# A change to a kernel

A Trainium2 kernel in raw Bass. Each change is traced through the code before it is run; then its result is given, and at the end why.

## The inputs

From the reference program:

~~~python
D_MODEL = 1024
BATCH = 1
SEQ = 256
DEPTH = 1
DEC_BATCH = 8
DEC_SEQ = 4
PAST_LEN = 2048
PAGE_SIZE = 128
D_MIX = D_MODEL
S5_WIDTH = D_MIX // 4
S5_GROUP = 16
S5_GROUPS = S5_WIDTH // S5_GROUP
S5_STATE = 64
RG_WIDTH = D_MIX // 4
RG_BLOCKS = 8
RG_BLOCK = RG_WIDTH // RG_BLOCKS
RG_CONV = 4
RG_C = 8.0
ML_WIDTH = D_MIX // 2
ML_HEADS = 4
ML_DK = ML_WIDTH // ML_HEADS
ML_DV = ML_WIDTH // ML_HEADS
ML_CHUNK = 64
N_EXPERTS = 32
TOP_K = 4
D_FF = D_MODEL
SWIGLU_LIMIT = 7.0
SWIGLU_ALPHA = 1.702
MOE_BLOCK = 128
EPS = 1e-5
IN_SIZES = (S5_WIDTH, RG_WIDTH, RG_WIDTH, ML_WIDTH, ML_WIDTH, ML_WIDTH, ML_WIDTH, ML_HEADS, ML_HEADS)
N_IN = sum(IN_SIZES)
IN_SPLITS = tuple(int(s) for s in np.cumsum(IN_SIZES)[:-1])
kernel_name = "hybrid_s5_rglru_mlstm_moe_step"
F32 = jnp.float32
~~~

The reference program's inputs, by name, type and shape:

~~~text
x_prompt: float32 [1, 256, 1024]
x_sample: float32 [8, 4, 1024]
state_s5_re: float32 [1, 8, 16, 64]
state_s5_im: float32 [1, 8, 16, 64]
state_rg_h: float32 [1, 8, 256]
state_rg_conv: float32 [1, 8, 3, 256]
state_ml_c: float32 [1, 8, 4, 128, 128]
state_ml_n: float32 [1, 8, 4, 128]
state_ml_m: float32 [1, 8, 4]
norm1_g: float32 [1, 1024]
w_in: float32 [1, 1024, 2824]
s5_lambda_re: float32 [1, 16, 64]
s5_lambda_im: float32 [1, 16, 64]
s5_log_step: float32 [1, 16]
s5_b_re: float32 [1, 16, 64, 16]
s5_b_im: float32 [1, 16, 64, 16]
s5_c_re: float32 [1, 16, 16, 64]
s5_c_im: float32 [1, 16, 16, 64]
s5_d: float32 [1, 256]
s5_glu_w: float32 [1, 256, 256]
s5_glu_b: float32 [1, 256]
rg_conv_w: float32 [1, 4, 256]
rg_conv_b: float32 [1, 256]
rg_wa: float32 [1, 8, 32, 32]
rg_ba: float32 [1, 256]
rg_wx: float32 [1, 8, 32, 32]
rg_bx: float32 [1, 256]
rg_lambda: float32 [1, 256]
ml_gate_bias: float32 [1, 8]
ml_norm_g: float32 [1, 512]
w_out: float32 [1, 1024, 1024]
norm2_g: float32 [1, 1024]
router_w: float32 [1, 1024, 32]
router_b: float32 [1, 32]
exp_w1: float32 [1, 32, 1024, 2048]
exp_b1: float32 [1, 32, 2048]
exp_w2: float32 [1, 32, 1024, 1024]
exp_b2: float32 [1, 32, 1024]
final_norm_g: float32 [1024]
~~~

## The kernel

This version passes the check below. Parts that the changes do not touch are left out, as marked.

~~~python
from contextlib import ExitStack
import math
import concourse.bass as bass
from concourse import mybir
ALU = mybir.AluOpType
ACT = mybir.ActivationFunctionType
AX = mybir.AxisListType
F32 = mybir.dt.float32
BF16 = mybir.dt.bfloat16
I32 = mybir.dt.int32
U32 = mybir.dt.uint32
D = 1024
KD = D // 128
TP, NB, NT = 256, 8, 4
TS = NB * NT
T = TP + TS
TILES = [(0, 128), (128, 128), (256, 32)]
# ... lines 18 to 21 left out
NE, TOPK, FF = 32, 4, 1024
NPAIR = NE // 2
SLOTS = 64
# ... lines 25 to 83 left out
        for _ in range(_times):
# ... lines 85 to 87 left out
def spread(v, axis, n):
    shape = list(v.shape)
    shape[axis] = n
    return v.broadcast_to(shape)
def build_program(nc, a, o):
    ctx = ExitStack()
    with ctx:
        def sb(name, shape, dt=F32):
            return ctx.enter_context(nc.sbuf_tensor(name, shape, dt))
        ring_a = sb("ring_a", [128, 6 * CH + 2 * H * NB])
        ring = ring_a[:, H * NB:H * NB + 6 * CH].rearrange("p (s n) -> p s n", s=6)
        xn = sb("xn", [128, 3, D])
        x1 = sb("x1", [128, 3, D])
        bsplit = sb("bsplit", [128, 3 * D], BF16)
        ident = sb("ident", [128, 128])
# ... lines 103 to 105 left out
        iota_s = sb("iota_s", [128, SLOTS])
# ... lines 107 to 109 left out
        st2 = sb("st2", [128, 16])
        psum = ctx.enter_context(nc.psum_tensor("psum", [128, 8, 512], F32))
# ... lines 112 to 123 left out
        def ms(name, shape, dt=F32):
            return mx.enter_context(nc.sbuf_tensor(name, shape, dt))
# ... lines 126 to 193 left out
        gact, sg1, uact = (carve(rb, [128, 2, 512]) for _ in range(3))
        g2b, gfb = sb("g2b", [128, D]), sb("gfb", [128, D])
        lg = sb("lg", [128, 3, NE])
        top = sb("top", [128, 3, 8])
        topi = sb("topi", [128, 3, 8], U32)
        topf = sb("topf", [128, 3, 8])
        gk = sb("gk", [128, 3, 8])
        msk, gts, tmp3 = sb("msk", [128, 3, NE]), sb("gts", [128, 3, NE]), sb("tmp3", [128, 3, NE])
        mskb = sb("mskb", [128, 3, NE], BF16)
# ... lines 203 to 212 stand in the diff
        def sem(name):
            if name not in sems:
                sems[name] = ctx.enter_context(nc.semaphore(name))
            return sems[name]
# ... lines 217 to 238 left out
        def vec(name, k=None):
            r, n = VEC[name]
            return vecs[:, r:r + n] if k is None else vecs[:, r + k:r + k + 1]
        ctx.enter_context(nc.allow_non_contiguous_dma(reason="a few rows of single values"))
        block = ctx.enter_context(nc.Block())
        def w_in_cols(c0_, n):
            return a["w_in"][0][:, c0_:c0_ + n].rearrange("(k p) n -> p k n", p=128)
# ... lines 246 to 256 stand in the diff
        VECTORS += [(name, a[name][0].rearrange("(j g) p -> j (g p)", g=2)) for name in ("s5_lambda_re", "s5_lambda_im")]
        def load_vector(eng, name, src):
            r, n = VEC[name]
# ... lines 260 to 284 stand in the diff
            for name, src in VECTORS[4:]:
                load_vector(sp, name, src)
            for c in range(6):
                if c == 1:
                    for x, name in enumerate(("s5_b_re", "s5_b_im")):
                        for gg in range(2):
                            sp.dma_start(b_in[64 * gg:64 * gg + 64, x], a[name][0].rearrange("(j g) p c -> g p j c", g=2)[gg]).then_inc(sem("b_loaded"), 16)
                    for gg in range(2):
                        sp.dma_start(sm[64 * gg:64 * gg + 64, 0, :], spread(a["s5_log_step"][0:1].rearrange("l (j g) -> l g j", g=2)[:, gg, :], 0, 64)).then_inc(sem("step_loaded"), 16)
# ... lines 294 to 315 left out
            sp.wait_ge(*at("w_in_used", 5))
            for h in range(H):
# ... lines 318 to 324 stand in the diff
                    sp.wait_ge(*at("s5_used", J5))
                sp.dma_start(slot_view(2 + n, 512), a["w_out"][0][:, n * 512:(n + 1) * 512].rearrange(
# ... lines 327 to 333 left out
            for x in range(2):
                src = stage[:, 5 + x, :]
                sp.dma_start(o[2 + x][0, 0].rearrange("(j g) p -> j (g p)", g=2), src[0:J5, :]).then_inc(sem("stored"), 16)
# ... lines 337 to 346 stand in the diff
            sp.wait_ge(*at("bias_ready", 1))
            sp.dma_start(x1[:, 0:2, :], a["x_prompt"][0].rearrange("(i p) n -> p i n", p=128)).then_inc(sem("x1_loaded"), 16)
            sp.dma_start(x1[0:TS, 2, :], a["x_sample"].rearrange("b t n -> (b t) n")).then_inc(sem("x1_loaded"), 16)
# ... lines 350 to 354 left out
            sp.dma_start(g2b[:], spread(a["norm2_g"][0:1, :], 0, 128)).then_inc(sem("router_loaded"), 16)
            sp.dma_start(rw[:], a["router_w"][0].rearrange("(k p) e -> p k e", p=128)).then_inc(sem("router_loaded"), 16)
            sp.dma_start(rbias[:], spread(a["router_b"][0:1, :], 0, 128)).then_inc(sem("router_loaded"), 16)
# ... lines 358 to 390 stand in the diff
            sp.wait_ge(sem("y_final"), 3)
            sp.dma_start(o[1].rearrange("b t n -> (b t) n"), x1[0:TS, 2, :]).then_inc(sem("stored"), 16)
            sp.wait_ge(sem("stored"), stored + 48)
        @block.gpsimd
        def _(pool):
# ... lines 396 to 414 left out
            for c in (0, 256):
                po(g.affine_select(out=causal[:, c:c + 128], in_=causal[:, c:c + 128], compare_op=ALU.is_ge, fill=0.0,
                                   base=0, pattern=[[1, 128]], channel_multiplier=-1))
            po(g.affine_select(out=causal[:, 384:416], in_=causal[:, 384:416], compare_op=ALU.is_ge, fill=0.0,
                               base=0, pattern=[[1, TS]], channel_multiplier=-1))
# ... lines 420 to 445 left out
            def bias_rest(part, step):
                pool.wait_ge(*at("bias_rounded", 3 * part + step + 1))
# ... lines 448 to 529 left out
        def _(act):
# ... lines 531 to 546 left out
            act.wait_ge(sem("step_loaded"), 32)
# ... lines 548 to 566 left out
            def bias_round(part, step):
# ... lines 568 to 572 left out
                last = part == 1 and step == 2
# ... lines 574 to 657 left out
            A(stage[0:9, 1:3, :], bank("rgT")[0:9, 0:256].rearrange("p (x n) -> p x n", x=2), ACT.Copy).then_inc(says_now("rg_staged"), 1)
            A(stage[0:27, 3:5, :], bank("rgT")[0:27, 256:512].rearrange("p (x n) -> p x n", x=2), ACT.Copy).then_inc(says_now("rg_staged"), 1)
            act.wait_ge(*at("rg_staged", 2))
            act.sem_inc(drained[FILLS["rgT"][0]], 1)
            await_fill(act, "s5T")
            A(stage[0:72, 5:7, :], bank("s5T")[0:72, 0:256].rearrange("p (x n) -> p x n", x=2), ACT.Copy).then_inc(says_now("s5_staged"), 1)
            act.wait_ge(*at("s5_staged", 1))
            act.sem_inc(drained[FILLS["s5T"][0]], 1)
            for i, (t0, n) in enumerate(TILES):
                if i == 2:
                    bias_round(1, 0)
                    for hh in range(2):
                        await_fill(act, f"cp{hh}")
                        A(cP[:, 2 * hh:2 * hh + 2, :], bank(f"cp{hh}")[:, 0:258].rearrange("p (h v) -> p h v", h=2), ACT.Copy).then_inc(drained[FILLS[f"cp{hh}"][0]], 1)
# ... lines 672 to 683 left out
            for x in range(2):
                await_fill(act, f"glu{x}")
                A(ri[:, x, :], bank(f"glu{x}")[:, 0:T], ACT.Sigmoid, bias=vec("s5_glu_b", x)).then_inc(drained[FILLS[f"glu{x}"][0]], 1)
# ... lines 687 to 689 left out
            for hh in range(2):
                A(nbuf[:, 32 + 2 * hh:34 + 2 * hh], cP[:, 2 * hh:2 * hh + 2, 128], ACT.Copy).then_inc(says_now("c_prompt"), 1)
            bias_round(1, 1)
            for h in range(H):
                await_fill(act, f"yT{h}")
                A(hT[:, 4 + h, :], bank(f"yT{h}")[:, 0:T], ACT.Copy, scale=vec("ml_norm_g", h)).then_inc(drained[FILLS[f"yT{h}"][0]], 1)
            bias_round(1, 2)
            await_fill(act, "nT")
            A(stage[0:36, 0, :], bank("nT")[0:36, 0:128], ACT.Copy).then_inc(says_now("n_staged"), 1)
            act.wait_ge(*at("n_staged", 1))
            act.sem_inc(drained[FILLS["nT"][0]], 1)
            for m, i in enumerate((0, 2, 1)):
                t0, n = TILES[i]
                act.wait_ge(*at("x1_added", m + 1))
                A(gfb[0:n, :], x1[0:n, i, :], ACT.Square, accum_out=st2[0:n, i:i + 1]).then_inc(says_now("ms2_ready"), 1)
                act.wait_ge(*at("ms2_ready", m + 1))
                A(st2[0:n, 4 + i:5 + i], st2[0:n, i:i + 1], ACT.Sqrt, scale=1.0 / D, bias=st2[0:n, 12:13]).then_inc(says_now("root2_ready"), 1)
                for hf in range(2):
                    name = f"h2T{2 * i + hf}"
                    copy_out(name, h2T[:, 4 * hf:4 * hf + 4, t0:t0 + n],
# ... lines 710 to 752 stand in the diff
                A(xn[0:n, i, :], x1[0:n, i, :], ACT.Square, accum_out=st2[0:n, i:i + 1]).then_inc(sem("ms3_ready"), 1)
                act.wait_ge(sem("ms3_ready"), i + 1)
                A(st2[0:n, 4 + i:5 + i], st2[0:n, i:i + 1], ACT.Sqrt, scale=1.0 / D, bias=st2[0:n, 12:13]).then_inc(sem("root3_ready"), 1)
        @block.vector
        def _(dve):
            n_self = [0]
            V = nc.vector
            def dv(ins, s=None, value=None):
                if s is None:
                    n_self[0] += 1
                    ins.then_inc(sem("dve_self"), 1)
                    dve.wait_ge(sem("dve_self"), n_self[0])
                else:
                    ins.then_inc(s, 1)
# ... lines 767 to 770 left out
            def says(ins, name, n):
                ins.then_inc(says_now(name), 1)
                dve.wait_ge(*at(name, n))
            TT, TSC, STT = V.tensor_tensor, V.tensor_scalar, V.scalar_tensor_tensor
# ... lines 775 to 793 left out
            for k in range(6):
                i, hf = k // 2, k % 2
                t0, n = TILES[i]
                await_fill(dve, f"hT{k}")
                drains(TT(hT[:, 4 * hf:4 * hf + 4, t0:t0 + n], bank(f"hT{k}").rearrange("p (k n) -> p k n", k=4)[:, :, 0:n],
# ... lines 799 to 1082 left out
            def weighted_half(i, c):
                n, cols = TILES[i][1], slice(512 * c, 512 * c + 512)
                TT(xn[0:n, i, cols], x1[0:n, i, cols], g2b[0:n, cols], ALU.mult).then_inc(says_now("x2_ready"), 1)
            def scale_rows(m, i):
# ... lines 1087 to 1089 left out
                for hf in range(2):
                    await_fill(dve, f"h2T{2 * i + hf}")
                dv(TSC(xn[0:n, i, :], xn[0:n, i, :], rs, None, ALU.mult))
            for m, i in enumerate((0, 2, 1)):
                t0, n = TILES[i]
                if i < 2:
                    for c in range(2):
# ... lines 1097 to 1100 left out
                        if c == 1:
                            dve.sem_inc(says_now("x1_added"), 1)
# ... lines 1103 to 1106 left out
                else:
                    await_fill(dve, "wo2")
                    for c in range(4):
                        xs = x1[0:n, i, 256 * c:256 * c + 256]
                        ins_ = TT(xs, xs, bank("wo2")[n * c:n * c + n, 0:256], ALU.add)
                        drains(ins_, "wo2") if c == 3 else dv(ins_)
                    dve.sem_inc(says_now("x1_added"), 1)
                    for c in range(2):
                        weighted_half(i, c)
# ... lines 1116 to 1123 stand in the diff
                ins_ = STT(out=lg[0:n, i, :], in0=bank("lg")[0:n, NE * i:NE * i + NE], scalar=st2[0:n, 4 + i:5 + i],
                           in1=rbias[0:n, :], op0=ALU.mult, op1=ALU.add)
                drains(ins_, "lg") if i == 1 else dv(ins_)
            for i in range(3):
                dv(V.max(top[:, i, :], lg[:, i, :]))
# ... lines 1129 to 1135 stand in the diff
            says(V.tensor_copy(mskb[:], msk[:]), "mask_ready", 1)
            dve.wait_ge(*at("top_exp", 1))
            dv(V.tensor_reduce(gk[:, :, 4:5], gk[:, :, 0:TOPK], AX.X, ALU.add))
            dv(V.reciprocal(gk[:, :, 4:5], gk[:, :, 4:5]))
            dv(TT(gk[:, :, 0:TOPK], gk[:, :, 0:TOPK], spread(gk[:, :, 4:5], 2, TOPK), ALU.mult))
            dv(TT(weighted, chosen, by_choice(gk), ALU.mult))
# ... lines 1142 to 1144 left out
            src = lambda v: v.rearrange("p i (q x) -> p q i x", x=2)
            for i0, i1, n in parts:
                dv(V.tensor_copy(pairs(sgate, i0, i1, n), src(gts[0:n, i0:i1, :])))
            await_fill(dve, "cum")
            cum = bank("cum")[:, 0:96].rearrange("p (i e) -> p i e", i=3)
            for i0, i1, n in parts:
# ... lines 1151 to 1226 stand in the diff
                dve.wait_ge(sem("root3_ready"), i + 1)
                dv(V.reciprocal(st2[0:n, 4 + i:5 + i], st2[0:n, 4 + i:5 + i]))
                STT(out=x1[0:n, i, :], in0=x1[0:n, i, :], scalar=st2[0:n, 4 + i:5 + i], in1=gfb[0:n, :],
                    op0=ALU.mult, op1=ALU.mult).then_inc(sem("y_final"), 1)
        @block.tensor
        def _(pe):
            M, TR = nc.tensor.matmul, nc.tensor.transpose
# ... lines 1234 to 1236 left out
            for k in range(6):
                i, hf = k // 2, k % 2
                t0, n = TILES[i]
# ... lines 1240 to 1245 left out
            pe.sem_inc(says_now("xn_used"), 1)
# ... lines 1247 to 1255 left out
            def tokens(name, c, col, i):
                await_bank(pe, name)
                t0, n = TILES[i]
# ... lines 1259 to 1267 left out
            def used(name, count):
                b, f = FILLS[name]
                pe.wait_ge(filled[b], f + 1)
                pe.sem_inc(says_now("w_in_used"), 1)
# ... lines 1272 to 1276 left out
            def s5_out(j):
# ... lines 1278 to 1281 left out
                M(out, wC[:, 2 + tt, r0:r0 + 32], s_i[:, j % 2, :], start=False, stop=True).then_inc(says_now("s5_used"), 1)
                if j % 4 == 3:
                    pe.wait_ge(*at("s5_used", j + 1))
                    pe.sem_inc(filled[FILLS[f"ys{tt}"][0]], 1)
# ... lines 1286 to 1455 left out
            def output(i, c, k):
                t0, n = TILES[i]
# ... lines 1458 to 1487 left out
            pe.sem_inc(says_now("mlstm_done"), 1)
# ... lines 1489 to 1498 left out
            def turn_rows(i, halves=(0, 1)):
                t0, n = TILES[i]
                for hf in halves:
                    pe.wait_ge(*at("x2_ready", (0, 4, 2)[i] + hf + 1))
# ... lines 1503 to 1507 left out
            def logits(i, hf):
                t0, n = TILES[i]
# ... lines 1510 to 1521 left out
            pe.sem_inc(says_now("w_out_used"), 1)
# ... lines 1523 to 1537 left out
            for i, (t0, n) in enumerate(TILES):
                for j in range(i + 1):
                    nj = TILES[j][1]
                    lhs = upper[0:nj, 0:n] if j == i else ones_bf[0:nj, 0:n]
                    M(bank("cum")[0:n, NE * i:NE * i + NE], lhs, mskb[0:nj, j, :], start=(j == 0), stop=(j == i))
# ... lines 1543 to 1645 stand in the diff
        "rg_wx", "rg_bx", "rg_lambda", "ml_gate_bias", "ml_norm_g", "w_out", "norm2_g", "router_w", "router_b",
        "exp_w1", "exp_b1", "exp_w2", "exp_b2", "final_norm_g"]
# ... lines 1648 to 1663 left out
~~~

## The check

Each version is built for the chip and then run in the instruction-level simulator with its race detector on. The run must end, and the outputs must be finite and agree with the reference within bounds. A version can fail by a data race, a semaphore race, a deadlock, NaN or inf, wrong values, a read of memory that it has not written, or a refusal by the build. The simulator fills memory that was never written with NaN and refuses most reads of bytes that still belong to an earlier tile.

## Change 1, to the kernel above

~~~diff
--- before.py
+++ after.py
@@ -203,10 +203,10 @@
         slot = sb("slot", [128, NPAIR + 1, 3, 2])
         sgate = sb("sgate", [128, NPAIR + 1, 3, 2])
         selb = sb("selb", [128, 2, SLOTS], BF16)
-        xg = sb("xg", [128, KD, 128])
+        xg = sb("xg", [128, KD, 2, 128])
         aT = sb("aT", [128, 8, 128])
         sgt = sb("sgt", [128, T])
-        S = sb("S", [128, 3, 2, SLOTS])
+        S = sb("S", [128, 2, 3, 2, SLOTS])
         SG = sb("SG", [128, 3, 2, SLOTS])
         yb = sb("yb", [128, 2, 512])
         sems = {}
@@ -246,11 +246,15 @@
         def slot_view(s, n):
             return ring[:, s, 0:KD * n].rearrange("p (k n) -> p k n", k=KD)
         WCH = [(U0, 512), (GR0, 512), (1024, 512), (1536, 512), (2048, 512), (2560, 256)]
-        BLOCKS = 6
-        DEPTH = 4
-        def ring_slot(b, x):
-            s = 2 * (b % DEPTH) + x
+        W1_STEPS, STEPS = KD, 12
+        DEPTH = 8
+        UNITS = [(0, 0), (1, 0), (0, 1), (1, 1), (2, None)]
+        ADDS = 8
+        def step_slot(il):
+            s = il % DEPTH
             return s, (ring[:, s, :] if s < 6 else ring_b[:, s - 6, :])
+        def slot_filled(il):
+            return sem(f"step_loaded{il % DEPTH}"), 16 * (il // DEPTH) + 16
         VECTORS = [(name, a[name][0].rearrange("(k p) -> k p", p=128)) for name in
                    ("norm1_g", "s5_d", "s5_glu_b", "rg_conv_b", "rg_ba", "rg_bx", "rg_lambda", "ml_norm_g")]
         VECTORS += [("rg_conv_w", a["rg_conv_w"][0].rearrange("t (k p) -> (t k) p", p=128))]
@@ -260,25 +264,15 @@
             eng.dma_start(vrow[r:r + n, :], src).then_inc(sem("vec_loaded"), 16)
         @block.sync
         def _(sp):
-            def load_block(pair, b, experts=(0, 1)):
-                which = b % BLOCKS
-                late = []
-                for x in experts:
-                    s, place = ring_slot(b, x)
-                    if which < 4:
-                        n0 = [0, FF, 512, FF + 512][which]
-                        dst = place.rearrange("p (k n) -> p k n", k=KD)
-                        src = a["exp_w1"][0][pair * 2 + x].rearrange("(k p) n -> p k n", p=128)[:, :, n0:n0 + 512]
-                    else:
-                        f0 = (which - 4) * 4
-                        dst = place.rearrange("p (k n) -> p k n", k=4)
-                        src = a["exp_w2"][0][pair * 2 + x].rearrange("(k p) n -> p k n", p=128)[:, f0:f0 + 4, :]
-                    if which == 5:
-                        late.append((dst[:, 2:4], src[:, 2:4]))
-                        dst, src = dst[:, 0:2], src[:, 0:2]
-                    sp.dma_start(dst, src).then_inc(sem(f"expert_chunk{s}"), 16)
-                for dst, src in late:
-                    sp.dma_start(dst, src).then_inc(sem("last_half"), 16)
+            def load_step(pair, il):
+                which = il % STEPS
+                s, place = step_slot(il)
+                if which < W1_STEPS:
+                    src = a["exp_w1"][0][bass.ds(pair * 2, 2), 128 * which:128 * which + 128, :].rearrange("x p n -> p x n")
+                else:
+                    f0 = 256 * (which - W1_STEPS)
+                    src = a["exp_w2"][0][bass.ds(pair * 2, 2), f0:f0 + 256, :].rearrange("x (p s) n -> p x (s n)", s=2)
+                sp.dma_start(place.rearrange("p (x n) -> p x n", x=2), src).then_inc(slot_filled(il)[0], 16)
             for i in range(2):
                 sp.dma_start(xn[:, i, :], a["x_prompt"][0, 128 * i:128 * i + 128, :]).then_inc(sem(f"x_loaded{i}"), 16)
             sp.dma_start(xn[0:TS, 2, :], a["x_sample"].rearrange("b t n -> (b t) n")).then_inc(sem("x_loaded2"), 16)
@@ -318,7 +312,7 @@
                 sp.dma_start(c0[:, h, :, 0:128], a["state_ml_c"][0, :, h].rearrange("b k v -> k b v")).then_inc(sem("c0_loaded"), 16)
             sp.dma_start(o[8].rearrange("l b h -> (l h) b"), gsm[0:H, 7, TP - 1:TP]).then_inc(sem("m_stored"), 16)
             sp.dma_start(o[15][0].rearrange("b h -> h b"), gsm[0:H, 7, TP + NT - 1:T:NT]).then_inc(sem("m_stored"), 16)
-            load_block(0, 0, (1,))
+            load_step(0, 1)
             sp.wait_ge(*at("w_in_used", 6))
             for n in range(2):
                 if n == 1:
@@ -337,10 +331,10 @@
                 sp.dma_start(o[9 + x][0].rearrange("b (j g) p -> (b j) (g p)", g=2), src[J5:9 * J5, :]).then_inc(sem("stored"), 16)
             sp.wait_ge(*at("s5_poly", 1))
             sp.wait_ge(*at("kw_ready", 1))
-            load_block(0, 3, (1,))
+            load_step(0, 7)
             sp.wait_ge(*at("c0_used", 1))
             sp.wait_ge(*at("vw_ready", H))
-            load_block(0, 2, (0,))
+            load_step(0, 4)
             sp.wait_ge(*at("c_prompt", 2))
             sp.dma_start(o[6][0, 0].rearrange("h k v -> k h v"), cP[:, :, 0:128]).then_inc(sem("cp_stored"), 16)
             sp.wait_ge(*at("y_turned", 1))
@@ -358,33 +352,34 @@
             sp.wait_ge(*at("n_staged", 1))
             sp.dma_start(o[14][0].rearrange("b h k -> (b h) k"), stage[0:32, 0, :]).then_inc(sem("stored"), 16)
             sp.dma_start(o[7][0, 0], stage[32:36, 0, :]).then_inc(sem("stored"), 16)
-            load_block(0, 2, (1,))
+            load_step(0, 5)
             sp.wait_ge(sem("cp_stored"), 16)
             sp.wait_ge(*at("rg_used", 1))
-            load_block(0, 3, (0,))
+            load_step(0, 6)
             sp.wait_ge(sem("c_stored"), 64)
-            load_block(0, 0, (0,))
+            load_step(0, 0)
             stored = 16 * 10
             sp.wait_ge(*at("w_out_used", 1))
-            load_block(0, 1)
+            load_step(0, 2)
+            load_step(0, 3)
             sp.wait_ge(*at("ms2_ready", 3))
             sp.dma_start(gfb[:], spread(a["final_norm_g"].rearrange("(a n) -> a n", a=1), 0, 128)).then_inc(sem("gf_loaded"), 16)
-            for b in range(DEPTH, 2 * BLOCKS):
-                sp.wait_ge(sem("block_done"), b + 1 - DEPTH)
-                load_block(b // BLOCKS, b)
+            for il in range(DEPTH, 2 * STEPS):
+                sp.wait_ge(sem("step_done"), il + 1 - DEPTH)
+                load_step(il // STEPS, il)
             with sp.Fori(1, NPAIR // 2) as q:
-                for b in range(2 * BLOCKS):
-                    sp.wait_ge(sem("block_done"), q * (2 * BLOCKS) + (b + 1 - DEPTH))
-                    load_block(q * 2 + b // BLOCKS, b)
+                for il in range(2 * STEPS):
+                    sp.wait_ge(sem("step_done"), q * (2 * STEPS) + (il + 1 - DEPTH))
+                    load_step(q * 2 + il // STEPS, il)
             sp.wait_ge(*at("count_ready", 1))
             most = sp.value_load(cnt[0:1, 0:1], min_val=0, max_val=T)
             with sp.If(most > SLOTS):
                 with sp.Fori(1, SWEEPS) as r:
                     with sp.If(most > r * SLOTS):
                         with sp.Fori(0, NPAIR // 2) as q:
-                            for b in range(2 * BLOCKS):
-                                sp.wait_ge(sem("block_done"), r * (NPAIR * BLOCKS) + q * (2 * BLOCKS) + (b + 1 - DEPTH))
-                                load_block(q * 2 + b // BLOCKS, b)
+                            for il in range(2 * STEPS):
+                                sp.wait_ge(sem("step_done"), r * (NPAIR * STEPS) + q * (2 * STEPS) + (il + 1 - DEPTH))
+                                load_step(q * 2 + il // STEPS, il)
             for i in range(2):
                 sp.wait_ge(sem("y_final"), i + 1)
                 sp.dma_start(o[0][0, 128 * i:128 * i + 128, :], x1[:, i, :]).then_inc(sem("stored"), 16)
@@ -710,43 +705,56 @@
                              bank(name)[:, 0:4 * 128].rearrange("p (k n) -> p k n", k=4)[:, :, 0:n])
             act.wait_ge(*at("top_diff", 1))
             A(gk[:, :, 0:TOPK], gk[:, :, 0:TOPK], ACT.Exp).then_inc(says_now("top_exp"), 1)
-            def gathered(g1):
-                for x in range(2):
-                    act.wait_ge(sem("gather_ready"), g1 * 2 - 1 + x)
-                    A(xg[:, 4 * x:4 * x + 4, :], psum[:, 6 + x, :].rearrange("p (k n) -> p k n", k=4), ACT.Copy).then_inc(sem("xg_copied"), 1)
-            def pair_steps(gp):
-                for x in range(2):
+            def gathered(t, part):
+                for x in (0, 1) if part is None else (part,):
+                    act.wait_ge(sem("gather_ready"), t * 4 + x + 1)
+                    A(xg[:, 2 * x:2 * x + 2], psum[:, 6 + x % 2, :].rearrange("p (k u n) -> p k u n", k=2, u=2),
+                      ACT.Copy).then_inc(sem("xg_copied"), 1)
+            def pair_steps(gp, t, onward):
+                def sigmoid(x):
                     act.wait_ge(sem("g_clipped"), gp * 2 + 1 + x)
                     A(sg1[:, x, :], gact[:, x, :], ACT.Sigmoid, scale=1.702).then_inc(sem("sig_ready"), 1)
-                gathered_at = gp * 2 + 2
-                act.wait_ge(sem("block_done"), gp * BLOCKS + 4)
-                for x in range(2):
-                    act.wait_ge(sem("gather_ready"), gathered_at + 1 + x)
-                    A(xg[:, 4 * x:4 * x + 4, :], psum[:, 6 + x, :].rearrange("p (k n) -> p k n", k=4), ACT.Copy).then_inc(sem("xg_copied"), 1)
-                for x in range(2):
+                def turned(x):
                     act.wait_ge(sem("aT_ready"), gp * 2 + 1 + x)
                     A(aT[:, 4 * x:4 * x + 4, :], psum[:, x, :].rearrange("p (k n) -> p k n", k=4), ACT.Copy).then_inc(sem("aT_copied"), 1)
-                act.wait_ge(sem("sgt_ready"), gp + 1)
-                A(sgt[:], psum[:, 6, 0:T], ACT.Copy).then_inc(sem("sgt_copied"), 1)
-                act.wait_ge(sem("block_done"), gp * BLOCKS + 6)
-                for x in range(2):
-                    A(yb[:, x, :], psum[:, 4 + x, :], ACT.Copy).then_inc(sem("y_copied"), 1)
-            def sweep(base):
-                with act.Fori(0, NPAIR // 2) as q:
-                    for u in range(2):
-                        pair_steps(base + q * 2 + u)
-            gathered(1)
+                def gates_turned():
+                    act.wait_ge(sem("sgt_ready"), gp + 1)
+                    A(sgt[:], psum[:, 2 if onward else 6, 0:T], ACT.Copy).then_inc(sem("sgt_copied"), 1)
+                if onward:
+                    gathered(t + 1, None)
+                    sigmoid(0)
+                    gathered(t + 1, 2)
+                    sigmoid(1)
+                    gathered(t + 1, 3)
+                    turned(0)
+                    gates_turned()
+                else:
+                    sigmoid(0)
+                    gates_turned()
+                    turned(0)
+                    sigmoid(1)
+                turned(1)
+                act.wait_ge(sem("y0_done"), gp + 1)
+                A(yb[:, 0, :], psum[:, 4, :], ACT.Copy).then_inc(sem("y_copied"), 1)
+                act.wait_ge(sem("step_done"), gp * STEPS + STEPS)
+                A(yb[:, 1, :], psum[:, 5, :], ACT.Copy).then_inc(sem("y_copied"), 1)
+            def two_pairs(t, last=False):
+                pair_steps(t * 2, t, False)
+                pair_steps(t * 2 + 1, t, not last)
+            def sweep(t0):
+                gathered(t0, None)
+                gathered(t0, 2)
+                gathered(t0, 3)
+                with act.Fori(0, NPAIR // 2 - 1) as q:
+                    two_pairs(t0 + q)
+                two_pairs(t0 + (NPAIR // 2 - 1), last=True)
             sweep(0)
             act.wait_ge(*at("count_ready", 1))
             most = act.value_load(cnt[0:1, 0:1], min_val=0, max_val=T)
             with act.If(most > SLOTS):
                 with act.Fori(1, SWEEPS) as r:
                     with act.If(most > r * SLOTS):
-                        g1 = r * (NPAIR + 1)
-                        for x in range(2):
-                            act.wait_ge(sem("regather_ready"), r * 2 - 1 + x)
-                            A(xg[:, 4 * x:4 * x + 4, :], psum[:, 6 + x, :].rearrange("p (k n) -> p k n", k=4), ACT.Copy).then_inc(sem("xg_recopied"), 1)
-                        sweep(r * NPAIR)
+                        sweep(r * (NPAIR // 2))
             A(st2[:, 14:15], st2[:, 12:13], ACT.Sqrt).then_inc(sem("table_reloaded"), 1)
             act.wait_ge(sem("sums_done"), 1)
             for i, (t0, n) in enumerate(TILES):
@@ -1116,8 +1124,6 @@
             dv(V.memset(lg[:], 0.0))
             dv(V.memset(slot[:], 0.0))
             dv(V.memset(sgate[:], 0.0))
-            dv(V.memset(yb[:], 0.0))
-            dv(V.memset(sgt[:], 0.0))
             scale_rows(2, 1)
             await_fill(dve, "lg")
             for i, n in ((0, 128), (2, TS), (1, 128)):
@@ -1129,7 +1135,7 @@
                 dv(V.max_index(topi[:, i, :], top[:, i, :], lg[:, i, :]))
             dv(V.tensor_copy(topf[:], topi[:]))
             says(TT(gk[:, :, 0:TOPK], top[:, :, 0:TOPK], spread(top[:, :, 0:1], 2, TOPK), ALU.subtract), "top_diff", 1)
-            chosen, weighted = (v[:].rearrange("p i x s -> p i (x s)").rearrange("p i (k e) -> p i k e", k=TOPK) for v in (S, SG))
+            chosen, weighted = (v.rearrange("p i x s -> p i (x s)").rearrange("p i (k e) -> p i k e", k=TOPK) for v in (S[:, 0], SG[:]))
             by_choice = lambda v: spread(v[:, :, 0:TOPK].unsqueeze(3), 3, NE)
             dv(TT(chosen, spread(spread(iota_e[:].unsqueeze(1).unsqueeze(1), 1, 3), 2, TOPK), by_choice(topf), ALU.is_equal))
             dv(V.tensor_reduce(msk[:], chosen.rearrange("p i k e -> p i e k"), AX.X, ALU.add))
@@ -1151,76 +1157,83 @@
                 dv(TT(pairs(slot, i0, i1, n), src(cum[0:n, i0:i1, :]), src(msk[0:n, i0:i1, :]), ALU.mult))
             def wide(v, p):
                 return spread(v[:, bass.ds(p, 1), :, :].rearrange("p a i x -> p (a i) x").unsqueeze(3), 3, SLOTS)
-            slots4 = spread(spread(iota_s[:].unsqueeze(1).unsqueeze(1), 1, 3), 2, 2)
-            def select(p):
-                return TT(S[:], wide(slot, p), slots4, ALU.is_equal)
+            slots4 = spread(spread(iota_s[:].unsqueeze(1).unsqueeze(1), 1, 6), 2, 2)
+            def select(q):
+                chosen_slots = slot[:, bass.ds(q * 2, 2), :, :].rearrange("p a i x -> p (a i) x")
+                return TT(S[:].rearrange("p u i x s -> p (u i) x s"), spread(chosen_slots.unsqueeze(3), 3, SLOTS), slots4, ALU.is_equal)
             def select_bias(p):
                 return TSC(selb[0:96], half[0:96], selid[0:96, bass.ds(p, 1)], None, ALU.is_equal)
-            def add_combined(c):
-                i, nn = c // 2, c % 2
-                n = TILES[i][1]
-                dst = x1[0:n, i, 512 * nn:512 * nn + 512]
-                return TT(dst, dst, psum[0:n, 6 + c % 2, :], ALU.add)
-            STEPS = 6
-            def pair_steps(p, gp, extra):
+            def add_combined(g0, banks):
+                for c, (i, nn) in enumerate(UNITS):
+                    dve.wait_ge(sem("combine_ready"), g0 * len(UNITS) + c + 1)
+                    n = TILES[i][1]
+                    if i < 2:
+                        dst = x1[0:n, i, 512 * nn:512 * nn + 512]
+                        TT(dst, dst, psum[0:n, banks[c], :], ALU.add).then_inc(sem("combine_added"), 1)
+                    else:
+                        for w in range(4):
+                            dst = x1[0:n, i, 256 * w:256 * w + 256]
+                            TT(dst, dst, psum[n * w:n * w + n, banks[c], 0:256], ALU.add).then_inc(sem("combine_added"), 1)
+            LOOP_BANKS, END_BANKS = (6, 7, 6, 7, 6), (6, 7, 0, 1, 2)
+            WAITED = 4
+            def pair_steps(q, gp, t, u, first=False, onward=False, last=False):
+                p = q * 2 + u
                 k = [0]
                 def dl(ins):
                     k[0] += 1
                     ins.then_inc(sem("dve_loop"), 1)
-                    dve.wait_ge(sem("dve_loop"), gp * STEPS + k[0])
-                dve.wait_ge(sem("sgt_ready"), gp)
-                dl(TT(SG[:], S[:], wide(sgate, p), ALU.mult))
-                dve.sem_inc(sem("sg_ready"), 1)
-                dve.wait_ge(sem("gather_ready"), gp * 2 + 2)
-                dl(select(p + 1))
-                dve.sem_inc(sem("s_ready"), 1)
+                    dve.wait_ge(sem("dve_loop"), gp * WAITED + k[0])
+                if not (first and u == 0):
+                    dve.wait_ge(sem("sgt_ready"), gp)
+                TT(SG[:], S[:, u], wide(sgate, p), ALU.mult).then_inc(sem("sg_ready"), 1)
+                if onward:
+                    dve.wait_ge(sem("gather_ready"), t * 4 + 4)
+                    dve.wait_ge(sem("sg_ready"), gp + 1)
+                    select(q + 1).then_inc(sem("s_ready"), 1)
+                if not (first and u == 0):
+                    add_combined(gp - 1, LOOP_BANKS)
                 for x in range(2):
-                    for c in (range(0, 2) if x == 0 else range(4, 6)):
-                        dve.wait_ge(sem("combine_ready"), gp * 6 + c + 1 + extra * 6)
-                        add_combined(c).then_inc(sem("combine_added"), 1)
-                    dve.wait_ge(sem("block_done"), gp * BLOCKS + 2 * x + 1)
-                    dve.wait_ge(sem("aT_ready"), gp * 2 - 0) if x == 0 else None
-                    TSC(gact[:, x, :], psum[:, 2 * x, :], 7.0, None, ALU.min).then_inc(sem("g_clipped"), 1)
+                    dve.wait_ge(sem("w1_done"), gp * 3 + 2 * x + 1)
+                    TSC(gact[:, x, :], psum[:, x, :], 7.0, None, ALU.min).then_inc(sem("g_clipped"), 1)
                     if x == 0:
-                        for c in range(2, 4):
-                            dve.wait_ge(sem("combine_ready"), gp * 6 + c + 1 + extra * 6)
-                            add_combined(c).then_inc(sem("combine_added"), 1)
-                    dve.wait_ge(sem("block_done"), gp * BLOCKS + 2 * x + 2)
-                    dl(TSC(uact[:, x, :], psum[:, 2 * x + 1, :], 7.0, -7.0, ALU.min, ALU.max))
+                        dve.wait_ge(sem("w1_done"), gp * 3 + 2)
+                    else:
+                        dve.wait_ge(sem("step_done"), gp * STEPS + W1_STEPS)
+                    dl(TSC(uact[:, x, :], psum[:, 2 + x, :], 7.0, -7.0, ALU.min, ALU.max))
                     dve.wait_ge(sem("g_clipped"), gp * 2 + 1 + x)
                     dl(STT(out=uact[:, x, :], in0=uact[:, x, :], scalar=1.0, in1=gact[:, x, :], op0=ALU.add, op1=ALU.mult))
                     dve.wait_ge(sem("sig_ready"), gp * 2 + 1 + x)
                     TT(gact[:, x, :], uact[:, x, :], sg1[:, x, :], ALU.mult).then_inc(sem("act_ready"), 1)
-                dve.wait_ge(sem("bias_used"), gp + 1)
-                select_bias(p + 1).then_inc(sem("selb_ready"), 1)
-                assert k[0] == STEPS
-            def sweep(base, extra):
-                with dve.Fori(0, NPAIR // 2) as q:
-                    for u in range(2):
-                        pair_steps(q * 2 + u, base + q * 2 + u, extra)
-                for c in range(6):
-                    dve.wait_ge(sem("combine_ready"), base * 6 + NPAIR * 6 + extra * 6 + c + 1)
-                    add_combined(c).then_inc(sem("combine_added"), 1)
-                V.memset(sgt[:], 0.0).then_inc(sem("sgt_cleared"), 1)
-            says(select(0), "s_ready", 1)
+                if not last:
+                    dve.wait_ge(sem("bias_used"), gp + 1)
+                    select_bias(p + 1).then_inc(sem("selb_ready"), 1)
+                assert k[0] == WAITED
+            def two_pairs(q, t, first=False, last=False):
+                pair_steps(q, t * 2, t, 0, first=first)
+                pair_steps(q, t * 2 + 1, t, 1, onward=not last, last=last)
+            def sweep(t0):
+                two_pairs(0, t0, first=True)
+                with dve.Fori(1, NPAIR // 2 - 1) as q:
+                    two_pairs(q, t0 + q)
+                two_pairs(NPAIR // 2 - 1, t0 + (NPAIR // 2 - 1), last=True)
+                add_combined(t0 * 2 + (NPAIR - 1), END_BANKS)
+            select(0).then_inc(sem("s_ready"), 1)
             dv(V.tensor_reduce(st2[:, 8:9], bank("cum")[:, 96:128], AX.X, ALU.max))
             says(V.tensor_copy(cnt[:], st2[:, 8:9]), "count_ready", 1)
-            says(select_bias(0), "selb_ready", 1)
-            sweep(0, 0)
+            select_bias(0).then_inc(sem("selb_ready"), 1)
+            dve.wait_ge(sem("s_ready"), 1)
+            sweep(0)
             most = dve.value_load(cnt[0:1, 0:1], min_val=0, max_val=T)
             with dve.If(most > SLOTS):
                 with dve.Fori(1, SWEEPS) as r:
                     with dve.If(most > r * SLOTS):
                         TSC(iota_s[:], iota_s[:], float(SLOTS), None, ALU.add).then_inc(sem("slots_moved"), 1)
                         dve.wait_ge(sem("slots_moved"), r)
-                        dve.wait_ge(sem("gather_ready"), r * (2 * NPAIR) + 2)
-                        dve.wait_ge(sem("selb_ready"), r * NPAIR + 1)
-                        select(0).then_inc(sem("reselected"), 1)
-                        select_bias(0).then_inc(sem("reselected"), 1)
-                        dve.wait_ge(sem("reselected"), r * 2)
-                        dve.wait_ge(sem("regather_ready"), r * 2)
-                        dve.sem_inc(sem("sweep_entered"), 1)
-                        sweep(r * NPAIR, r)
+                        dve.wait_ge(sem("sg_ready"), r * NPAIR)
+                        select(0).then_inc(sem("s_ready"), 1)
+                        select_bias(0).then_inc(sem("selb_ready"), 1)
+                        dve.wait_ge(sem("s_ready"), r * (NPAIR // 2) + 1)
+                        sweep(r * (NPAIR // 2))
             V.tensor_copy(st2[0:1, 13:14], x1[0:1, 0, 0:1]).then_inc(sem("sums_done"), 1)
             dve.wait_ge(sem("gf_loaded"), 16)
             for i, (t0, n) in enumerate(TILES):
@@ -1543,103 +1556,132 @@
             for i, (t0, n) in enumerate(TILES):
                 m = M(bank("cum")[:, 96:128], ones_bf[0:n, :], mskb[0:n, i, :], start=(i == 0), stop=(i == 2))
             ends_fill(m, "cum")
-            W1COL = [0, 2, 1, 3]
-            def gather(name):
-                for c in range(KD):
+            def gather(part):
+                for c in range(4 * part, 4 * part + 4):
                     for i, (t0, n) in enumerate(TILES):
-                        m = M(psum[:, 6 + c // 4, 128 * (c % 4):128 * (c % 4) + 128], xn[0:n, i, 128 * c:128 * c + 128],
-                              S[0:n, i].rearrange("p x s -> p (x s)"), start=(i == 0), stop=(i == 2))
-                    if c % 4 == 3:
-                        m.then_inc(sem(name), 1)
-            def combine(c):
-                i, nn = c // 2, c % 2
+                        m = M(psum[:, 6 + c // 2 % 2, 256 * (c % 2):256 * (c % 2) + 256], xn[0:n, i, 128 * c:128 * c + 128],
+                              S[0:n, :, i].rearrange("p u x s -> p u (x s)"), start=(i == 0), stop=(i == 2))
+                    if c % 2 == 1:
+                        m.then_inc(sem("gather_ready"), 1)
+            def combine(c, bk):
+                i, nn = UNITS[c]
                 t0, n = TILES[i]
-                M(psum[0:n, 6 + c % 2, :], sgt[:, t0:t0 + n], yb[:, nn, :], start=True, stop=True).then_inc(sem("combine_ready"), 1)
+                if i < 2:
+                    m = M(psum[0:n, bk, :], sgt[:, t0:t0 + n], yb[:, nn, :], start=True, stop=True)
+                else:
+                    for w in range(4):
+                        m = M(psum[n * w:n * w + n, bk, 0:256], sgt[:, t0:t0 + n], yb[:, w // 2, 256 * (w % 2):256 * (w % 2) + 256],
+                              start=True, stop=True)
+                m.then_inc(sem("combine_ready"), 1)
             def bias(bk, col):
                 return M(psum[:, bk, :], selb[0:96].rearrange("p x s -> p (x s)"), bsplit[0:96, col:col + 512], start=True, stop=False)
-            def pair_steps(gp, twos, u, extra):
-                def await_chunks(w):
-                    for x in range(2):
-                        s, _ = ring_slot(BLOCKS * u + w, x)
-                        pe.wait_ge(sem(f"expert_chunk{s}"), twos * 48 + 16 * ((BLOCKS * u + w) // DEPTH) + 16)
+            def pair_steps(gp, t, u, first=False, onward=False):
+                def await_step(w):
+                    il = STEPS * u + w
+                    filled_slot, value = slot_filled(il)
+                    pe.wait_ge(filled_slot, t * 48 + value)
+                    return step_slot(il)[1]
+                def w1_step(k):
+                    if u == 0 and k % 2 == 0:
+                        pe.wait_ge(sem("xg_copied"), t * 4 + k // 2 + 1)
+                    w = await_step(k)
+                    for bk in (0, 2, 1, 3):
+                        for x in range(2):
+                            m = M(psum[64 * x:64 * x + 64, bk, :], xg[:, k, u, 64 * x:64 * x + 64],
+                                  w[:, 2048 * x + 512 * bk:2048 * x + 512 * bk + 512], start=False, stop=(k == KD - 1))
+                        if k == KD - 1 and bk != 3:
+                            m.then_inc(sem("w1_done"), 1)
+                    m.then_inc(sem("step_done"), 1)
+                def w2_step(j):
+                    w = await_step(W1_STEPS + j)
+                    for s, nn in ((0, 0), (0, 1), (1, 0), (1, 1)) if j < 3 else ((0, 0), (1, 0), (0, 1), (1, 1)):
+                        for x in range(2):
+                            m = M(psum[64 * x:64 * x + 64, 4 + nn, :], aT[:, 2 * j + s, 64 * x:64 * x + 64],
+                                  w[:, 2048 * x + 1024 * s + 512 * nn:2048 * x + 1024 * s + 512 * nn + 512],
+                                  start=False, stop=(j == 3 and s == 1))
+                        if j == 3 and (s, nn) == (1, 0):
+                            m.then_inc(sem("y0_done"), 1)
+                    m.then_inc(sem("step_done"), 1)
                 def turn_activations(x):
                     pe.wait_ge(sem("act_ready"), gp * 2 + 1 + x)
                     for c in range(4):
-                        m = TR(psum[:, x, 128 * c:128 * c + 128], gact[:, x, 128 * c:128 * c + 128], ident[:])
+                        f0 = 256 * (c // 2) + c % 2
+                        m = TR(psum[:, x, 128 * c:128 * c + 128], gact[:, x, f0:256 * (c // 2) + 256:2], ident[:])
                     m.then_inc(sem("aT_ready"), 1)
+                def turn_gates(bk):
+                    pe.wait_ge(sem("sg_ready"), gp + 1)
+                    for i, (t0, n) in enumerate(TILES):
+                        m = TR(psum[:, bk, t0:t0 + n], SG[0:n, i].rearrange("p x s -> p (x s)"), ident[0:n, 0:n])
+                    m.then_inc(sem("sgt_ready"), 1)
+                combining = not (first and u == 0)
                 pe.wait_ge(sem("selb_ready"), gp + 1)
-                pe.wait_ge(sem("xg_copied"), gp * 2 + 2)
-                for w in range(4):
-                    if w < 2:
-                        pe.wait_ge(sem("aT_copied"), gp * 2 + 0)
-                    bias(w, [0, FF, 512, FF + 512][w])
-                    await_chunks(w)
-                    for k in range(KD):
-                        for x in range(2):
-                            m = M(psum[64 * x:64 * x + 64, w, :], xg[:, k, 64 * x:64 * x + 64],
-                                  ring_slot(BLOCKS * u + w, x)[1][:, 512 * k:512 * k + 512], start=False, stop=(k == KD - 1))
-                    m.then_inc(sem("block_done"), 1)
-                    if w < 3:
-                        for c in (2 * w, 2 * w + 1):
+                for bk in range(4):
+                    if bk == 2 and combining:
+                        pe.wait_ge(sem("sgt_copied"), gp)
+                    bias(bk, 512 * bk)
+                for k in range(KD):
+                    w1_step(k)
+                    if combining and k < 3:
+                        for c in (2 * k, 2 * k + 1) if k < 2 else (4,):
                             if c < 2:
-                                if c == 0:
+                                pe.wait_ge(sem("y_copied"), gp * 2 - 1)
+                            else:
+                                if c == 2:
                                     pe.wait_ge(sem("y_copied"), gp * 2)
-                                    pe.wait_ge(sem("sgt_copied"), gp)
-                            else:
-                                pe.wait_ge(sem("combine_added"), gp * 6 + c - 1 + extra * 6)
-                            combine(c)
-                    if w == 2:
-                        pe.wait_ge(sem("combine_added"), gp * 6 + 6 + extra * 6)
-                        pe.wait_ge(sem("s_ready"), gp + 2)
-                        gather("gather_ready")
-                turn_activations(0)
-                pe.wait_ge(sem("sg_ready"), gp + 1)
-                pe.wait_ge(sem("xg_copied"), gp * 2 + 3)
-                for i, (t0, n) in enumerate(TILES):
-                    m = TR(psum[:, 6, t0:t0 + n], SG[0:n, i].rearrange("p x s -> p (x s)"), ident[0:n, 0:n])
-                m.then_inc(sem("sgt_ready"), 1)
+                                pe.wait_ge(sem("combine_added"), (gp - 1) * ADDS + c - 1)
+                            combine(c, 6 + c % 2)
+                    if not combining and k == 2:
+                        pe.wait_ge(sem("xg_copied"), t * 4 + 2)
+                        gather(1)
+                    if onward and k == 4:
+                        pe.wait_ge(sem("combine_added"), gp * ADDS)
+                        pe.wait_ge(sem("s_ready"), t + 2)
+                        gather(0)
+                if onward:
+                    pe.wait_ge(sem("xg_copied"), t * 4 + 6)
+                    gather(1)
+                    turn_activations(0)
+                    turn_gates(2)
+                else:
+                    pe.wait_ge(sem("xg_copied"), t * 4 + 4)
+                    if combining:
+                        pe.wait_ge(sem("combine_added"), gp * ADDS)
+                    turn_gates(6)
+                    turn_activations(0)
                 for nn in range(2):
                     m = bias(4 + nn, 2 * FF + 512 * nn)
                 m.then_inc(sem("bias_used"), 1)
+                pe.wait_ge(sem("aT_copied"), gp * 2 + 1)
+                w2_step(0)
                 turn_activations(1)
-                for hf in range(2):
-                    await_chunks(4 + hf)
-                    pe.wait_ge(sem("aT_copied"), gp * 2 + 1 + hf)
-                    for k in range(4):
-                        if hf == 1 and k == 2:
-                            pe.wait_ge(sem("last_half"), gp * 32 + 32)
-                        for nn in range(2):
-                            for x in range(2):
-                                m = M(psum[64 * x:64 * x + 64, 4 + nn, :], aT[:, 4 * hf + k, 64 * x:64 * x + 64],
-                                      ring_slot(BLOCKS * u + 4 + hf, x)[1][:, 1024 * k + 512 * nn:1024 * k + 512 * nn + 512],
-                                      start=False, stop=(hf == 1 and k == 3))
-                    m.then_inc(sem("block_done"), 1)
-            def sweep(base, base_twos, extra):
-                with pe.Fori(0, NPAIR // 2) as q:
-                    for u in range(2):
-                        pair_steps(base + q * 2 + u, base_twos + q, u, extra)
-                pe.wait_ge(sem("y_copied"), base * 2 + NPAIR * 2)
-                pe.wait_ge(sem("sgt_copied"), base + NPAIR)
-                pe.wait_ge(sem("xg_copied"), base * 2 + NPAIR * 2 + 2)
-                for c in range(6):
-                    if c >= 2:
-                        pe.wait_ge(sem("combine_added"), base * 6 + NPAIR * 6 + extra * 6 + c - 1)
-                    combine(c)
+                w2_step(1)
+                pe.wait_ge(sem("aT_copied"), gp * 2 + 2)
+                w2_step(2)
+                w2_step(3)
+            def two_pairs(t, first=False, last=False):
+                pair_steps(t * 2, t, 0, first=first)
+                pair_steps(t * 2 + 1, t, 1, onward=not last)
+            def sweep(t0):
+                pe.wait_ge(sem("s_ready"), t0 + 1)
+                gather(0)
+                two_pairs(t0, first=True)
+                with pe.Fori(1, NPAIR // 2 - 1) as q:
+                    two_pairs(t0 + q)
+                two_pairs(t0 + (NPAIR // 2 - 1), last=True)
+                gp = t0 * 2 + (NPAIR - 1)
+                pe.wait_ge(sem("sgt_copied"), gp + 1)
+                for c in range(len(UNITS)):
+                    pe.wait_ge(sem("y_copied"), gp * 2 + (1 if c < 2 else 2))
+                    combine(c, (6, 7, 0, 1, 2)[c])
             stay_busy(8)
-            pe.wait_ge(sem("s_ready"), 1)
-            gather("gather_ready")
-            sweep(0, 0, 0)
+            sweep(0)
             pe.wait_ge(*at("count_ready", 1))
             most = pe.value_load(cnt[0:1, 0:1], min_val=0, max_val=T)
             with pe.If(most > SLOTS):
                 with pe.Fori(1, SWEEPS) as r:
                     with pe.If(most > r * SLOTS):
-                        pe.wait_ge(sem("sgt_cleared"), r)
-                        pe.wait_ge(sem("reselected"), r * 2)
-                        gather("regather_ready")
-                        pe.wait_ge(sem("xg_recopied"), r * 2)
-                        pe.sem_inc(sem("sweep_entered"), 1)
-                        sweep(r * NPAIR, r * (NPAIR // 2), r)
+                        pe.wait_ge(sem("combine_added"), r * (NPAIR * ADDS))
+                        sweep(r * (NPAIR // 2))
 _INS = ["x_prompt", "x_sample", "state_s5_re", "state_s5_im", "state_rg_h", "state_rg_conv", "state_ml_c",
         "state_ml_n", "state_ml_m", "norm1_g", "w_in", "s5_lambda_re", "s5_lambda_im", "s5_log_step", "s5_b_re",
         "s5_b_im", "s5_c_re", "s5_c_im", "s5_d", "s5_glu_w", "s5_glu_b", "rg_conv_w", "rg_conv_b", "rg_wa", "rg_ba",
~~~

### Trace

1. Hunks in order.
- Buffers: `xg` becomes [128,KD,2,128] (+4 KiB per partition); `S` becomes [128,2,3,2,SLOTS] (+1.5 KiB).
- Ring: 8 slots, 12 steps a pair; new `slot_filled` uses the semaphores `step_loaded0..7`; `UNITS`, `ADDS = 8`.
- SP: `load_step` is one DMA per step; prologue steps 1, 7, 4, 5, 6, 0, 2, 3; loops wait on `step_done`.
- ACT: four gather copies per two pairs from banks 6/7; `sgt` from bank 2 or 6; new `y0_done`.
- DVE: memsets of `yb`, `sgt` removed; `select` covers two pairs; combine banks; new `w1_done`.
- PE: W1 steps over banks 0..3, W2 over 4..5, strided transposes, new sweep; `last_half`, `regather_ready`, `reselected`, `sgt_cleared` go.

2. Names. `sem` caches by string. The new `step_loaded{il % DEPTH}` always carries a digit; the mixer's `sem("step_loaded")` (two DMAs, ACT waits for 32) carries none. The strings differ, so the counts stay apart. The SBUF total cannot be formed, since `CH` and most buffers are left out; growth is 5.5 KiB.

3. Ring counts. 24 steps over 8 slots give 3 fills, 48 a trip, matching `t * 48 + value`. For t=0, il=9: slot 1, value 32; SP loaded it after `step_done >= 2`, which step 1 raises. For t=1, il=0: value 64; SP waits `24 + 1 - 8 = 17`, the completion of step 16, slot 0's last user. Prologue slots match the old `2b+x`: (0,x=1)→1, (3,1)→7, (2,0)→4, (2,1)→5, (3,0)→6, (0,0)→0, block 1→2, 3. A slot holds 2×2048 values for W1 and 2×(2×1024) for W2, 4096 as before.

4. Layout. W1 banks 0, 1 take columns 0..1023, banks 2, 3 columns 1024..2047; `bias(bk, 512 * bk)` agrees. `w1_done` rises after banks 0, 2, 1: DVE waits `gp*3+1` for bank 0, `+2` for bank 2, `+3` for bank 1, `step_done >= gp*12+8` for bank 3. W2 step j holds row 256j+2p+s on partition p. `aT[:, 4x+c]` holds features 512x + 256(c//2) + c%2 + 2p; chunk 2j+s has x=j//2, c=2(j%2)+s, giving 256j+2p+s. The two sides match. The slice for c=1 is 1:256:2, 128 elements of fp32.

5. Gather counts. Each t raises `gather_ready` by 4: increments 1..4 are banks 6, 7, 6, 7 holding chunks (0,1), (2,3), (4,5), (6,7), as ACT's `xg[:, 2x:2x+2]` expects. Two groups share a bank in sequence, each finished before the next `start`; the Trainium skill (PSUM — Partial Sum Buffer) says `start` clears bits and keeps data. `gather(1)` waits `xg_copied >= t*4+6` (onward) or `t*4+2` (first), both copies of part 0. At t=0, u=0, k=4 waits `xg_copied >= 3`, and `gather(1)` was issued at k=2, so no cycle forms.

6. Overwrite of `xg` while W1 reads it? For gp=1, ACT's `gathered(1, None)` writes chunks 0..3 after `gather_ready >= 5, 6`, raised by matmuls issued after `w1_step(4)`. The Trainium skill (TensorE: Matmul & The Clock Gate) states that matmuls complete in program order, so steps 0..3 are done. Chunks 4..7 wait for 7, 8, raised by `gather(1)` after k=7.

7. Removed memsets. With `first and u == 0` neither PE nor DVE combines. The first `combine` (gp=1, k=0) follows `sgt_copied >= 1` and `y_copied >= 1` and reads `yb[:, 0]` for c=0, 1; c=2 waits `y_copied >= 2` before `yb[:, 1]`. Both buffers are written by ACT first.

8. Combine counts, gp=1: c=2 waits `combine_added >= 1` (bank 6 freed), c=3 `>= 2`, c=4 `>= 3` (c=2's add). Four single adds and four quarter adds make 8 = `ADDS`; `gather(0)` waits 8. For gp=2: c=0, 1 at k=0 write banks 6, 7, which ACT read for `xg_copied` 7, 8. `w1_step(0)` waits only `xg_copied >= 5`, but at gp=1 ACT issued those copies before `turned(1)`, and PE waited `aT_copied >= 4`. For odd gp, c=0 writes bank 6 after `sgt_copied >= gp`; bank 7 was freed by `xg_copied >= t*4+4` and `combine_added` in the previous pair. The c=4 quarter adds read PSUM partitions 32w with an SBUF input at 0, the form of the `wo2` lines; only one input lies in PSUM and one in SBUF.

9. Banks 0..3 at the next pair's `bias`. Banks 0, 1: PE waited `aT_copied` for both. Bank 3: DVE's clamp is `dl`-waited before `act_ready` for x=1, which PE waits. Bank 2 with `turn_gates(2)`: issued after `turn_activations(0)`, whose `act_ready >= gp*2+1` follows the bank 2 clamp; the later `bias(2)` waits `sgt_copied >= gp`. At a new sweep's first pair PE waited `sgt_copied` and `combine_added >= r*128`, covering `END_BANKS` (6, 7, 0, 1, 2).

10. Bank 2 against bank 3 readers: ACT reads bank 2, DVE bank 3, different banks. Bank 6 at u=0: ACT copies `sgt` after `sgt_ready`, which follows all DVE adds. At the sweep's end PE writes 6, 7, 0, 1, 2; the last pair ran `turn_gates(6)` and `sgt_copied >= gp+1` precedes them.

11. Banks 4, 5. ACT reads bank 4 after `y0_done`, raised at j=3 after both (0,0) and (1,0), while PE still writes bank 5 only. The next `bias(4 + nn)` follows `y_copied >= gp*2` waited at c=2; in a later sweep's first pair, the end loop's wait covers it. Does ACT's write to `yb[:, 0]` meet combine c=4's read? That matmul precedes `y0_done` on PE. `sgt` likewise sits behind `sgt_ready`.

12. `S` and `SG`. `select(q+1)` waits `gather_ready >= t*4+4` (PE done with `S`) and `sg_ready >= gp+1` (DVE done). For gp=2 the `SG` product reads the new `S` with no `s_ready` wait, but it follows `dl` waits on later DVE work and `w1_done` waits; PE's `gather(0)` waited `s_ready >= t+2` before step 7 raised `w1_done`. `SG` is rewritten after `sgt_ready >= gp`; in a later sweep the chain runs through `combine_ready`. `s_ready` gains 8 a sweep, `selb_ready` 16, matching `r*8+1` and `gp+1`. `gact` at gp+1 is written after `w1_done`, later on PE than both transposes.

13. Deadlock, gp=1: DVE waits `sgt_ready >= 1`, `gather_ready >= 4`, selects, adds; PE needs `s_ready >= 2` only at k=4. ACT's order (copies 5, 6, sigmoid 0, copy 7, sigmoid 1, copy 8, turned 0) puts `sigmoid(1)` before `turned(0)`; `g_clipped` for x=1 follows DVE's `act_ready` for x=0, which needs only `sigmoid(0)`. No cycle.

14. First entry: `select(0)` loses its self-wait, replaced by `dve.wait_ge(sem("s_ready"), 1)`. The first `gather(0)` into banks 6, 7 has the same wait as before; which bank `cum` holds is in lines left out.

15. Weighing. No fault follows from the printed lines. The riskiest new access is `combine` into banks 6, 7 at k=0 of an even pair after ACT's copies 7 and 8; `pe.wait_ge(sem("aT_copied"), gp * 2 + 2)` closes it only through ACT's order, on a different semaphore, so a race report remains possible. SBUF growth and the new operand forms are the next risks. The forecast is a pass.

Verdict before the run: it passes the check (chance of passing: 62 in 100).

### Result

The version failed with a data race.

~~~text
RaceCondition: Single-core race (core 0)
READ(x1) without proper synchronization with prior op WRITE(x1) which is DVE instruction #693, but this READ is only synchronized with DVE instructions through #692.
Prior Instruction I-2934 : DVE TensorTensor wait:S[combine_ready]>=76 out=[dt.float32@x1_set:[[3072, 128], [1, 512]]] in=[dt.float32@x1_set:[[3072, 128], [1, 512]], dt.float32@psum_set+3072:[[4096, 128], [1, 512]]] op=AluOpType.add  update:S[combine_added]++1
Current Instruction I-3525 : DVE TensorCopy out=[dt.float32@st2_set+13:[[16, 1], [1, 1]]] in=[dt.float32@x1_set:[[3072, 1], [1, 1]]]  update:S[sums_done]++1
~~~

## Trying a fix

The write is I-2934, DVE instruction #693: `combine_ready` >= 76 is 15 * 5 + 1, unit 0 of the closing `add_combined` (pair 15), adding into `x1[:, 0, 0:512]`. The read is I-3525, the copy of `x1[0:1, 0, 0:1]` that raises `sums_done`; it is synchronized only through #692. Before the change PE's closing `combine(c)` waited for `combine_added` from c=2 on, so DVE's later `combine_ready` waits also proved the first adds complete. `END_BANKS` gives all five units separate banks and removes those waits; queue order alone does not cover the read. The repair must show DVE its own adds. At the end of DVE's `sweep`, all earlier pairs and this one have raised (t0 * 2 + NPAIR) * ADDS, 128 for sweep 0. Placed there, it serves both the plain and the overflow path and keeps PE's separate banks.

~~~diff
--- before.py
+++ after.py
@@ -1218,4 +1218,5 @@
                 two_pairs(NPAIR // 2 - 1, t0 + (NPAIR // 2 - 1), last=True)
                 add_combined(t0 * 2 + (NPAIR - 1), END_BANKS)
+                dve.wait_ge(sem("combine_added"), (t0 * 2 + NPAIR) * ADDS)
             select(0).then_inc(sem("s_ready"), 1)
             dv(V.tensor_reduce(st2[:, 8:9], bank("cum")[:, 96:128], AX.X, ALU.max))
~~~

Each pair gives 4 whole and 4 quarter adds, so 16 pairs raise exactly 128 and the wait is met by DVE's own queued adds; no other engine waits in a new order. The copy and the final reads of `x1` then follow every add. Inside the loop the self-waits on `dve_loop` already separate adds of successive pairs. No memory is added. What remains is a value error or a later fault in the tail that the race report hid. Chance of passing: 86 in 100.

The patched version passed the check.

The run confirms that one wait at the end of DVE's `sweep` closes the race; the patched version was not run on a chip. The patch supplies the missing chain and keeps PE's closing units on separate banks. Its cost is that DVE waits for its own last adds before it goes on. The count of 128 is for sweep 0.

## Why change 1 failed

The rule comes from the message: a DVE read needs a wait or an explicit drain that covers the DVE write, and issue order does not count.

Before the change the chain ran through PE: at c = 2 the end loop waited for `combine_added` >= 97, the add of c = 0 after 16·6 = 96 loop adds, and DVE then waited on the `combine_ready` that followed.

For this pair likely only the checker objects (chip not run): seven adds lie between, the Trainium skill (VectorE: DVE Perf Modes) measured that one intervening DVE op removes such a stale read, and no printed line reads `st2` column 13.

The trace in hindsight. No step visited `V.tensor_copy(st2[0:1, 13:14], x1[0:1, 0, 0:1]).then_inc(sem("sums_done"), 1)`, printed as context after the rewritten DVE sweep. Step 10 reached the end loop but checked only PE's writes: "At the sweep's end PE writes 6, 7, 0, 1, 2". It never followed `x1`, which DVE's closing adds write. Step 1 listed four of the semaphores that vanish by name but not the removed `if c >= 2:` with its wait on `combine_added`. Listing that wait and asking what orders the closing adds before the next DVE read of `x1` would have shown no chain.

Step 15's "No fault follows from the printed lines" is false. The access it named as a risk, `combine` into banks 6, 7 after ACT's copies, stands unchanged in the patched version, which passed. The counts in steps 2, 3, 5, 8 and 12 recount correctly.

To carry over. When a change removes a wait, here because a PSUM bank is no longer reused, check whether that wait also carried the only semaphore chain between a write and a later access of the same bytes, two instructions of one engine and unchanged lines after the loop included.
